# A change to a kernel

A Trainium2 kernel in Tile for eight cores. Each change is traced through the code before it is run; then its result is given, and at the end why.

## The inputs

From the reference program:

~~~python
D_MODEL = 2048
BATCH = 1
SEQ = 256
DEPTH = 1
PLE_DIM = 256
EPS = 1e-6
SSM_EXPAND = 2
D_INNER = SSM_EXPAND * D_MODEL
SSM_HEAD_DIM = 64
SSM_HEADS = D_INNER // SSM_HEAD_DIM
SSM_GROUPS = 8
HEADS_PER_GROUP = SSM_HEADS // SSM_GROUPS
D_STATE = 128
CONV_WIDTH = 4
CHUNK = 128
CONV_DIM = D_INNER + 2 * SSM_GROUPS * D_STATE
D_POOL = D_MODEL
POOL_WINDOWS = (2, 4, 8, 16)
POOL_GROUPS = len(POOL_WINDOWS)
POOL_GROUP_DIM = D_POOL // POOL_GROUPS
D_FF = ((8 * D_MODEL // 3 + 255) // 256) * 256
IN_PROJ_DIM = D_INNER + CONV_DIM + SSM_HEADS + D_POOL + 2 * D_MODEL
kernel_name = "hybrid_ssd_pool_gated_block"
_drawn_inputs = setup_float32
def setup_float32(seed: int = 0) -> dict:
    key = jax.random.key(0)
    ks = jax.random.split(key, 24)
    f32 = jnp.float32
    def nrm(k, shape, scale):
        return jax.random.normal(k, shape, f32) * scale
    def gain(k, shape):
        return 1.0 + 0.1 * jax.random.normal(k, shape, f32)
    dt0 = jnp.exp(jax.random.uniform(ks[5], (DEPTH, SSM_HEADS), f32, math.log(1e-3), math.log(1e-1)))
    dt_bias = dt0 + jnp.log(-jnp.expm1(-dt0))
    a_log = jnp.log(jax.random.uniform(ks[6], (DEPTH, SSM_HEADS), f32, 1.0, 16.0))
    return {
        "x": nrm(ks[0], (BATCH, SEQ, D_MODEL), 1.0),
        "p": nrm(ks[1], (DEPTH, BATCH, SEQ, PLE_DIM), 1.0),
        "w_in": nrm(ks[2], (DEPTH, D_MODEL, IN_PROJ_DIM), D_MODEL ** -0.5),
        "conv_w": nrm(ks[3], (DEPTH, CONV_WIDTH, CONV_DIM), CONV_WIDTH ** -0.5),
        "conv_b": nrm(ks[4], (DEPTH, CONV_DIM), 0.02),
        "dt_bias": dt_bias,
        "a_log": a_log,
        "d_skip": gain(ks[7], (DEPTH, SSM_HEADS)),
        "ssm_norm_g": gain(ks[8], (DEPTH, D_INNER)),
        "w_ssm_out": nrm(ks[9], (DEPTH, D_INNER, D_MODEL), D_INNER ** -0.5),
        "w_pool_grp": nrm(ks[10], (DEPTH, POOL_GROUPS, POOL_GROUP_DIM, POOL_GROUP_DIM), POOL_GROUP_DIM ** -0.5),
        "pool_scale": gain(ks[11], (DEPTH, D_POOL)),
        "w_pool_out": nrm(ks[12], (DEPTH, D_POOL, D_MODEL), D_POOL ** -0.5),
        "w_mix_out": nrm(ks[13], (DEPTH, D_MODEL, D_MODEL), D_MODEL ** -0.5),
        "g_pre_mix": gain(ks[14], (DEPTH, D_MODEL)),
        "g_post_mix": gain(ks[15], (DEPTH, D_MODEL)),
        "g_pre_ffn": gain(ks[16], (DEPTH, D_MODEL)),
        "g_post_ffn": gain(ks[17], (DEPTH, D_MODEL)),
        "w_ffn_in": nrm(ks[18], (DEPTH, D_MODEL, 2 * D_FF), D_MODEL ** -0.5),
        "w_ffn_out": nrm(ks[19], (DEPTH, D_FF, D_MODEL), D_FF ** -0.5),
        "w_ple_proj": nrm(ks[20], (DEPTH, PLE_DIM, D_MODEL), PLE_DIM ** -0.5),
        "w_ple_gate": nrm(ks[21], (DEPTH, D_MODEL, D_MODEL), D_MODEL ** -0.5),
    }
def setup_float32(seed=0):
    import zlib
    import numpy as np
    out = dict(_drawn_inputs(seed))
    spreads = {}
    factors = {'conv_b': 3.431}
    for name, (base, spread) in spreads.items():
        noise = np.random.default_rng([zlib.crc32(name.encode()), seed]).standard_normal(out[name].shape)
        drawn = base * np.exp(spread * noise) if base else spread * noise
        out[name] = __import__('jax').numpy.asarray(drawn.astype(out[name].dtype))
    for name, factor in factors.items():
        out[name] = (out[name] * factor).astype(out[name].dtype)
    return out
def setup_inputs():
    return {k: jnp.asarray(v).astype(jnp.bfloat16) for k, v in setup_float32(0).items()}
~~~

## The kernel

This version passes the check below. Parts that the changes do not touch are left out, as marked.

~~~python
import ml_dtypes
import numpy as np
import concourse.bass as bass
from concourse import mybir
BF = mybir.dt.bfloat16
F32 = mybir.dt.float32
ALU = mybir.AluOpType
ACT = mybir.ActivationFunctionType
ENG = mybir.EngineType
GROUPS = [list(range(8))]
EPS = 1e-6
NEG = -1.0e30
# ... lines 13 to 22 left out
def pool_matrices():
    t = np.arange(256)[None, :]
    s = np.arange(256)[:, None]
    ms = []
    for w in (2, 4, 8, 16):
        m = ((s <= t) & (s > t - w)) / np.minimum(t + 1, w).astype(np.float64)
        m = m - (s == t)
        ms.append(m)
    return np.stack(ms).astype(np.float32).astype(ml_dtypes.bfloat16)
def kernel(tc, ins, outs):
    nc = tc.nc
    out = outs[0]
    ds = bass.ds
    x = ins["x"][0]
    with (
        tc.sbuf_pool(name="cst", bufs=1) as cst,
        tc.sbuf_pool(name="wts", bufs=1) as wts,
        tc.sbuf_pool(name="act", bufs=1) as act,
        tc.sbuf_pool(name="tmp", bufs=2) as tmp,
        tc.psum_pool(name="psa", bufs=1) as psa,
        tc.manual_schedule(engines={ENG.PE, ENG.Activation, ENG.DVE, ENG.SP}),
    ):
        rA = act.tile([128, 4096], BF, name="rA")
# ... lines 46 to 66 stand in the diff
        pat = {"ag": dict(repeat="R p f -> S p R f"), "a2a": dict(rearrange="R p S f -> S p R f")}[kind]
        inc = cc.remote_dma_broadcast_einops(dst_t, src_ap, remote_sem=s, **pat)
        cc.wait_inc(s, inc, acquire=[dst_t])
    def mmtile(shape, dt=F32, name="mm"):
        return psa.tile(shape, dt, name=name, tag="mm", bufs=4)
    def sptile(shape, dt=F32, name="sp"):
        return psa.tile(shape, dt, name=name, tag="sp", bufs=2)
    def cptile(shape, dt=F32, name="cp"):
        return psa.tile(shape, dt, name=name, tag="cp", bufs=2)
    def k1(shape, dt, name):
        return tmp.tile(shape, dt, name=name, tag="k1", bufs=7)
    def k2(shape, dt, name):
        return tmp.tile(shape, dt, name=name, tag="k2", bufs=7)
    def k4(shape, dt, name):
        return tmp.tile(shape, dt, name=name, tag="k4", bufs=3)
    def region(t, i, n):
        return t[:, i * 8 * n:(i + 1) * 8 * n].rearrange("p (r f) -> p r f", r=8)
    pall = region(W, 0, 1024)
# ... lines 85 to 94 stand in the diff
    onef = cst.tile([128, 128], F32, name="onef")
    msk = cst.tile([128, 128], BF, name="msk")
    sel = cst.tile([72, 8, 128], BF, name="sel")
    epst = cst.tile([128, 1], F32, name="epst")
# ... lines 99 to 110 stand in the diff
    G.affine_select(msk[:], msk[:], pattern=[[1, 128]], compare_op=ALU.is_ge, fill=NEG,
                    base=0, channel_multiplier=-1)
    G.memset(sel[:], 0.0)
    for q in range(3):
        s_ = sel[32 * q:32 * q + 8]
        G.memset(s_, 1.0)
        G.affine_select(s_, s_, pattern=[[-1, 8], [0, 128]], compare_op=ALU.is_equal, fill=0.0,
# ... lines 118 to 127 stand in the diff
        step = min(width, 256)
        for i in range(0, width, step):
            sync.dma_start(out=t[:, :, i:i + step], in_=w_in[:, :, ds(pid * width + (base + i), step)])
# ... lines 131 to 153 stand in the diff
    w_b, w_c = w_bc[:, 0], w_bc[:, 1]
    w_u = load_in("w_u", 10304, 256)
    mtab = nc.inline_tensor(pool_matrices(), name="pool_windows")
    m_sb = cst.tile([128, 2, 256], BF, name="m_sb")
    sync.dma_start(
        out=m_sb[:],
        in_=mtab[:].rearrange("g (a p) t -> g p a t", p=128)[ds(pid // 2, 1)].rearrange("g p a t -> (g p) a t"),
    )
    w_grp = wts.tile([128, 2, 512], BF, name="w_grp")
    sync.dma_start(
        out=w_grp[:],
        in_=ins["w_pool_grp"][0].rearrange("g (h c p) d -> (g h) p c d", h=2, p=128)[ds(pid, 1)]
        .rearrange("g p c d -> (g p) c d"),
    )
# ... lines 168 to 173 stand in the diff
        tc.add_manual_dep(ld.ins, name, SYNC, reason="pace")
    def paced(dst, src):
        ld = sync.dma_start(out=dst, in_=src)
        if len(chain) >= 3:
            pace_after(ld, chain[-3])
# ... lines 179 to 186 stand in the diff
    sync.dma_start(out=pt[:], in_=ins["p"][0, 0].rearrange("(a p) k -> p a k", p=128))
    w_po = wts.tile([128, 16, 256], BF, name="w_po", tag="w_bc")
    pov = ins["w_pool_out"][0].rearrange("(c p) n -> p c n", p=128)
    for i in range(2):
        paced(w_po[:, 8 * i:8 * i + 8], pov[:, 8 * i:8 * i + 8])
    w_so = wts.tile([128, 32, 256], BF, name="w_so", tag="w_x")
    sov = ins["w_ssm_out"][0].rearrange("(c p) n -> p c n", p=128)
    for i in range(4):
        paced(w_so[:, 8 * i:8 * i + 8], sov[:, 8 * i:8 * i + 8])
    w_mx = wts.tile([128, 2, 2048], BF, name="w_mx", tag="w_u")
    mxv = ins["w_mix_out"][0].rearrange("(c p) n -> p c n", p=128)
    for i in range(2):
        paced(w_mx[:, i], mxv[:, i])
    w_f = W[:].rearrange("p (c n) -> p c n", c=16)
    fv = ins["w_ffn_in"][0].rearrange("(c p) n -> p c n", p=128)
    def load_f(cuts):
        for lo, hi in zip(cuts, cuts[1:]):
            ks = slice(lo, hi)
            paced(w_f[:, ks, 0:704], fv[:, ks, ds(pid * 704, 704)])
# ... lines 206 to 212 stand in the diff
    w_pg = wts.tile([128, 16, 256], BF, name="w_pg", tag="w_gp")
    def load_fo(after):
        for i in range(4):
            ld = paced(w_o1[:, i], fo[128 * i:128 * i + 128, :])
            if i == 0:
                pace_after(ld, after)
        paced(w_o2[:, 0], fo[512:640, :])
        paced(w_o2[0:64, 1], fo[640:704, :])
        V.memset(w_o2[64:128, 1], 0.0)
    def load_pg(after):
        pgv = ins["w_ple_gate"][0].rearrange("(c p) n -> p c n", p=128)
        for i in range(2):
            ld = paced(w_pg[:, 8 * i:8 * i + 8], pgv[:, 8 * i:8 * i + 8])
            if i == 0:
                pace_after(ld, after)
    def rsq(dst, src, scale, lname):
        l = tmp.tile(list(dst.shape), F32, name=lname)
        A.activation(l[:], src, ACT.Ln, scale=scale, bias=epst[:])
        A.activation(dst, l[:], ACT.Exp, scale=-0.5)
    def sigmoid(e, src):
        A.activation(e, src, ACT.Exp, scale=-1.0)
        A.activation(e, e, ACT.Ln, bias=1.0)
        A.activation(e, e, ACT.Exp, scale=-1.0)
# ... lines 236 to 242 stand in the diff
    g_pre = act.tile([128, 16], F32, name="g_pre")
    V.tensor_copy(g_pre[:], gps_[:])
    ss = act.tile([128, 4], F32, name="ss")
    sst = act.tile([128, 2], F32, name="sst")
    rx = act.tile([128, 2], F32, name="rx")
    junk = k4([128, 2, 1024], BF, "junk")
    xn = k4([128, 2048], BF, "xn0"), k4([128, 2048], BF, "xn1")
    for a in range(2):
        A.activation(junk[:, 0], xt[:, a, 0:1024], ACT.Square, accum_out=ss[:, 2 * a:2 * a + 1])
        V.scalar_tensor_tensor(junk[:, 1], xt[:, a, 1024:2048], 1.0, xt[:, a, 1024:2048], op0=ALU.mult,
                               op1=ALU.mult, accum_out=ss[:, 2 * a + 1:2 * a + 2])
        V.tensor_tensor(sst[:, a:a + 1], ss[:, 2 * a:2 * a + 1], ss[:, 2 * a + 1:2 * a + 2], ALU.add)
# ... lines 255 to 261 stand in the diff
        for g4 in range(4):
            for c in range(4):
                k = 4 * g4 + c
                T.transpose(tps[g4][:, c, tk], xn[a][:, k * 128:(k + 1) * 128], idb[:])
        for g4 in range(4):
            if (a, g4) in ((0, 1), (0, 3), (1, 1)):
                for c in range(4):
                    k = 4 * g4 + c
                    A.activation(gx[:, k, tk], tps[g4][:, c, tk], ACT.Copy, scale=g_pre[:, k:k + 1])
            else:
                V.tensor_tensor(gx[:, 4 * g4:4 * g4 + 4, tk], tps[g4][:, :, tk],
                                g_pre[:, 4 * g4:4 * g4 + 4].unsqueeze(2).to_broadcast([128, 4, 128]), ALU.mult)
    def proj(ps, w, c0):
        for k in range(16):
            T.matmul(ps, lhsT=w[:, k, c0:c0 + 128], rhs=gx[:, k], start=k == 0, stop=k == 15)
    px = [mmtile([128, 2, 256], name="pj")]
    proj(px[0][:, 0], w_x, 0)
    dps = cptile([128, 2, 8], name="dps")
    for a in range(2):
        for k in range(16):
            T.matmul(dps[:, a], lhsT=gx[:, k, a * 128:(a + 1) * 128], rhs=w_dt[:, k], start=k == 0, stop=k == 15)
    ab = act.tile([128, 8], F32, name="ab")
    A.activation(ab[:], hp[:, 1, :], ACT.Exp)
    dv = act.tile([128, 2, 8], F32, name="dv")
    V.tensor_tensor(dv[:], dps[:], hp[:, 0, :].unsqueeze(1).to_broadcast([128, 2, 8]), ALU.add)
    da = act.tile([128, 2, 8], F32, name="da")
    A.activation(da[:], dv[:], ACT.Abs)
    A.activation(da[:], da[:], ACT.Exp, scale=-1.0)
    A.activation(da[:], da[:], ACT.Ln, bias=1.0)
    dt = act.tile([128, 2, 8], F32, name="dt")
    V.scalar_tensor_tensor(dt[:], dv[:], 0.0, da[:], op0=ALU.max, op1=ALU.add)
    dta = act.tile([128, 2, 8], F32, name="dta")
    V.scalar_tensor_tensor(dta[:], dt[:], -1.0, ab[:].unsqueeze(1).to_broadcast([128, 2, 8]), op0=ALU.mult,
                           op1=ALU.mult)
    cv = act.tile([128, 6, 256], BF, name="cv")
    accs = {}
    def conv_taps(ch, ps):
        wk = ([pc[:, 4 * k + ch:4 * k + ch + 1] for k in range(4)] if ch < 4 else
              [pc[:, 16 + 4 * (ch - 4) + k:17 + 4 * (ch - 4) + k] for k in range(4)])
        acc = k1([128, 256], F32, "acc")
        accs[ch] = acc
        A.activation(acc[:], ps, ACT.Identity, scale=wk[3], bias=pc[:, 24 + ch:25 + ch])
        for s in (1, 2, 3):
            V.scalar_tensor_tensor(acc[:, s:256], ps[:, 0:256 - s], wk[3 - s], acc[:, s:256],
                                   op0=ALU.mult, op1=ALU.add)
    def conv_silu(ch):
# ... lines 308 to 324 stand in the diff
    cum = k1([8, 256], F32, "cum")
    V.tensor_tensor_scan(cum[:], one8[:], cps[:], 0.0, ALU.mult, ALU.add)
    c1 = k1([8, 256], F32, "c1")
    c2 = k1([8, 256], F32, "c2")
    hi1 = k1([8, 256], BF, "hi1")
    V.tensor_copy(spl[0:8], cum[:])
    V.tensor_tensor(c1[:], cum[:], spl[0:8], ALU.subtract)
    V.tensor_copy(hi1[:], c1[:])
# ... lines 333 to 338 stand in the diff
        ps = cptile([128, 2, 256], name="cum0")
        for q in range(2):
            h = 2 * hh + q
            T.matmul(ps[:, q], lhsT=sel[:, h], rhs=spl[:], start=True, stop=False, skip_group_check=True)
            T.matmul(ps[:, q, 0:128], lhsT=idb[:], rhs=msk[:], start=False, stop=True, skip_group_check=True)
        for q in range(2):
            h = 2 * hh + q
            A.activation(dec0[:, h], ps[:, q], ACT.Exp, bias=ncum[:, 0, h:h + 1])
    def decay1(hh):
        ps = cptile([128, 4, 128], name="cum1")
        for q in range(4):
            h = 4 * hh + q
            T.matmul(ps[:, q], lhsT=sel[:, h], rhs=spl[:, 128:256], start=True, stop=False)
            T.matmul(ps[:, q], lhsT=idb[:], rhs=msk[:], start=False, stop=True)
        for q in range(4):
            h = 4 * hh + q
# ... lines 355 to 394 stand in the diff
        sigmoid(e[:], ps[:])
# ... lines 396 to 401 stand in the diff
                 skip_group_check=True)
        T.matmul(plp[:, c, 128:256], lhsT=ut[:, 1, c * 128:(c + 1) * 128], rhs=m_sb[:, 1, 128:256],
# ... lines 404 to 425 stand in the diff
    xtp = sptile([128, 2, 512], BF, name="xtp")
    for a in range(2):
        for c in range(4):
            T.transpose(xtp[:, a, c * 128:(c + 1) * 128], cv[:, c, a * 128:(a + 1) * 128], idb[:])
    xdt = k2([128, 2, 8, 64], BF, "xdt")
# ... lines 431 to 438 stand in the diff
    for a in range(2):
        tk = slice(128 * a, 128 * a + 128)
        ps = sptile([128, 4, 128], name="yps")
        yps.append(ps)
        for c in range(4):
            T.matmul(ps[:, c], lhsT=dg[:, c], rhs=cv[:, c, tk], start=c == 0, stop=False, skip_group_check=True)
        for c in range(4):
            for hh in range(2):
                h = 2 * c + hh
                pr = slice(64 * hh, 64 * hh + 64)
                T.matmul(ps[pr, c], lhsT=xdt[:, 0, h], rhs=dec0[:, h, tk], start=False, stop=a == 0,
                         skip_group_check=True)
                if a == 1:
                    T.matmul(ps[pr, c], lhsT=xdt[:, 1, h], rhs=dec1[:, h], start=False, stop=True,
                             skip_group_check=True)
# ... lines 454 to 460 stand in the diff
        ysq.append(q)
    def ynorm(a):
        ps = cptile([128, 128], name="yss")
        for c in range(4):
            T.matmul(ps[:], lhsT=oneb[:], rhs=ysq[a][:, c], start=c == 0, stop=c == 3)
        ry = k1([128, 128], F32, "ry")
# ... lines 467 to 474 stand in the diff
        e = k2([128, 2, 256], F32, nm)
        for q in range(2):
            proj(ps[:, q], w, 128 * q)
            yield
        sigmoid(e[:], ps[:])
        eg.append(e)
        yield
    g1 = gate(w_gp, "egp")
    next(g1)
    ynorm(0)
# ... lines 485 to 492 stand in the diff
        for g in range(4):
            V.tensor_tensor(pv[:, g, 0, :, tk], pv[:, g, 0, :, tk], pv[:, g, 1, :, tk], ALU.add)
    pairsum(0)
# ... lines 496 to 525 stand in the diff
            V.tensor_copy(o, i)
    m1s = []
    def pool_out(h):
        tk = slice(128 * h, 128 * h + 128)
        ps = mmtile([128, 2, 128], name="pop")
        for q in range(2):
            for k in range(16):
                T.matmul(ps[:, q], lhsT=w_po[:, k, q * 128:(q + 1) * 128], rhs=pv[:, k // 4, 0, k % 4, tk],
                         start=k == 0, stop=k == 15)
        m1 = k1([128, 2, 128], F32, "m1")
        mul(m1[:], egp[:, :, tk], ps[:])
        m1s.append(m1)
    def ssm_mix(h, fill=()):
        fill = iter(fill)
# ... lines 540 to 606 stand in the diff
    pool_out(0)
    pairsum(1)
    ssm_mix(0)
    pool_out(1)
# ... lines 611 to 617 stand in the diff
    def ffn_in(h, fill=()):
        fill = iter(fill)
        hv = ha[h].rearrange("p r (c t) -> p c r t", t=16)
        hid = hids[h]
        for m in range(6):
            gps = mmtile([128, 2, 128], name="gup")
            for q in range(2 if m < 5 else 1):
                c0 = 128 * m if q == 0 else 768 + 128 * m
                for k in KO:
                    T.matmul(gps[:, q], lhsT=w_f[:, k, c0:c0 + 128], rhs=hv[:, k], start=k == KO[0],
                             stop=k == KO[-1])
            if m > 0:
                next(fill, None)
            n = 128 if m < 5 else 64
            e = tmp.tile([128, 128], F32, name="fe")
            sigmoid(e[0:n], gps[0:n, 0])
# ... lines 634 to 705 stand in the diff
~~~

## The check

Each version is built for the chip and then run in the instruction-level simulator with its race detector on. The run must end, and the outputs must be finite and agree with the reference within bounds. A version can fail by a data race, a semaphore race, a deadlock, NaN or inf, wrong values, a read of memory that it has not written, or a refusal by the build. The simulator fills memory that was never written with NaN and refuses most reads of bytes that still belong to an earlier tile. Tile gives a tile its slot at its first write; tiles of one tag take their slots in the order in which the code first writes them, while other ready work may be reordered; a deadlock over slots is found when the kernel is built.

## Change 1, to the kernel above

~~~diff
--- before.py
+++ after.py
@@ -46,21 +46,19 @@
         rB = act.tile([128, 4096], BF, name="rB")
         rC = act.tile([128, 8192], BF, name="rC")
         W = act.tile([128, 16 * 1408], BF, name="W")
-        xt = rA[:].rearrange("p (a n) -> p a n", a=2)
+        xt = W[:, 12288:16384].rearrange("p (a n) -> p a n", a=2)
         gpr = act.tile([16, 128], BF, name="gpr")
         nc.scalar.dma_start(out=gpr[:], in_=ins["g_pre_mix"][0].rearrange("(c p) -> c p", p=128))
         for a in range(2):
             for i in range(2):
                 nc.sync.dma_start(out=xt[:, a, 1024 * i:1024 * i + 1024],
                                   in_=x[a * 128:(a + 1) * 128, 1024 * i:1024 * i + 1024])
-        pid = nc.sync.partition_id()
-        pid_v = nc.vector.partition_id()
-        pid_a = nc.scalar.partition_id()
         shared = [rA[:], rB[:], rC[:], W[:, 0:8192]]
-        with tc.collective(replica_groups=GROUPS, shared_outs=shared, sems=13) as cc:
-            body(tc, nc, ins, out, ds, pid, pid_v, pid_a, cst, wts, act, tmp, psa, rA, rB, rC, W, xt, gpr, cc)
-def body(tc, nc, ins, out, ds, pid, pid_v, pid_a, cst, wts, act, tmp, psa, rA, rB, rC, W, xt, gpr, cc):
-    V, A, T = nc.vector, nc.scalar, nc.tensor
+        with tc.collective(replica_groups=GROUPS, shared_outs=shared, sems=16) as cc:
+            body(tc, nc, ins, out, ds, cst, wts, act, tmp, psa, rA, rB, rC, W, xt, gpr, cc)
+def body(tc, nc, ins, out, ds, cst, wts, act, tmp, psa, rA, rB, rC, W, xt, gpr, cc):
+    V, A, T, G = nc.vector, nc.scalar, nc.tensor, nc.gpsimd
+    A.preload_act_table_set("natural_log_exp_and_others")
     sem = iter(cc.sems)
     def xchg(dst_t, src_ap, kind):
         s = next(sem)
@@ -85,10 +83,6 @@
     yall = [region(rC, h, 512) for h in range(2)]
     rm = [region(rA, h, 256) for h in range(2)]
     ha = [region(rB, h, 256) for h in range(2)]
-    rf = [region(rC, h, 256) for h in range(2)]
-    xa = [region(rC, 2 + h, 256) for h in range(2)]
-    og = [region(rA, h, 256) for h in range(2)]
-    G = nc.gpsimd
     idf = cst.tile([128, 128], F32, name="idf")
     idb = cst.tile([128, 128], BF, name="idb")
     oneb = cst.tile([128, 128], BF, name="oneb")
@@ -99,12 +93,26 @@
     V.memset(oneb[:], 1.0)
     V.memset(epst[:], EPS)
     V.memset(onef[:], 1.0)
+    G.affine_select(idb[:], oneb[:], pattern=[[-1, 128]], compare_op=ALU.is_equal, fill=0.0,
+                    base=0, channel_multiplier=1)
+    pidg = G.partition_id()
+    prm = act.tile([30, 128], BF, name="prm")
+    prn = act.tile([56, 128], BF, name="prn")
+    hp = act.tile([128, 3, 8], BF, name="hp")
+    cw = ins["conv_w"][0]
+    cb_ = ins["conv_b"][0]
+    for i, nm in enumerate(("dt_bias", "a_log")):
+        G.dma_start(out=hp[:, i, :], in_=ins[nm][0][ds(pidg * 8, 8)].partition_broadcast(128))
+    G.dma_start(out=prm[0:16, :].rearrange("(k c) p -> k c p", k=4),
+                in_=cw[:, ds(pidg * 512, 512)].rearrange("k (c p) -> k c p", p=128))
+    for i in range(2):
+        G.dma_start(out=prm[16 + 4 * i:20 + 4 * i, :], in_=cw[:, ds(pidg * 128 + 4096 + 1024 * i, 128)])
+    G.dma_start(out=prm[24:28, :], in_=cb_[ds(pidg * 512, 512)].rearrange("(c p) -> c p", p=128))
+    G.dma_start(out=prm[28:30, :], in_=cb_[4096:6144].rearrange("(b n) -> b n", b=2)[:, ds(pidg * 128, 128)])
     spl = act.tile([72, 256], BF, name="spl")
     V.memset(spl[:], 0.0)
     one8 = act.tile([8, 256], F32, name="one8")
     V.memset(one8[:], 1.0)
-    G.affine_select(idb[:], oneb[:], pattern=[[-1, 128]], compare_op=ALU.is_equal, fill=0.0,
-                    base=0, channel_multiplier=1)
     G.affine_select(idf[:], onef[:], pattern=[[-1, 128]], compare_op=ALU.is_equal, fill=0.0,
                     base=0, channel_multiplier=1)
     G.memset(msk[:], 0.0)
@@ -118,10 +126,7 @@
                         base=0, channel_multiplier=1)
     sync = nc.sync
     x = ins["x"][0]
-    hp = act.tile([128, 3, 8], BF, name="hp")
-    for i, nm in enumerate(("dt_bias", "a_log")):
-        A.dma_start(out=hp[:, i, :], in_=ins[nm][0][ds(pid_a * 8, 8)].partition_broadcast(128))
-    A.preload_act_table_set("natural_log_exp_and_others")
+    pid = sync.partition_id()
     w_in = ins["w_in"][0].rearrange("(c p) n -> p c n", p=128)
     def load_in(name, base, width, tag=None):
         t = wts.tile([128, 16, width], BF, name=name, tag=tag or name)
@@ -131,23 +136,6 @@
         return t
     w_dt = load_in("w_dt", 10240, 8)
     w_x = load_in("w_x", 4096, 512)
-    prm = act.tile([86, 128], BF, name="prm")
-    cw = ins["conv_w"][0]
-    cb_ = ins["conv_b"][0]
-    def prow(r0, n, src):
-        sync.dma_start(out=prm[r0:r0 + n, :], in_=src)
-    for k in range(4):
-        prow(4 * k, 4, cw[k, ds(pid * 512, 512)].rearrange("(c p) -> c p", p=128))
-    prow(24, 4, cb_[ds(pid * 512, 512)].rearrange("(c p) -> c p", p=128))
-    for i in range(2):
-        prow(16 + 4 * i, 4, cw[:, ds(pid * 128 + 4096 + 1024 * i, 128)])
-    prow(28, 2, cb_[4096:6144].rearrange("(b n) -> b n", b=2)[:, ds(pid * 128, 128)])
-    prow(30, 4, ins["ssm_norm_g"][0][ds(pid * 512, 512)].rearrange("(c p) -> c p", p=128))
-    prow(34, 4, ins["pool_scale"][0].rearrange("(g n) -> g n", g=4)[ds(pid // 2, 1), :]
-         .rearrange("g (c p) -> (g c) p", p=128))
-    for i, nm in enumerate(("g_post_mix", "g_pre_ffn", "g_post_ffn")):
-        prow(38 + 16 * i, 16, ins[nm][0].rearrange("(c p) -> c p", p=128))
-    sync.dma_start(out=hp[:, 2, :], in_=ins["d_skip"][0][ds(pid * 8, 8)].partition_broadcast(128))
     w_bc = wts.tile([128, 2, 16, 128], BF, name="w_bc")
     for i in range(2):
         sync.dma_start(out=w_bc[:, i], in_=w_in[:, :, ds(pid * 128 + 8192 + 1024 * i, 128)])
@@ -168,6 +156,14 @@
     w_z = load_in("w_z", 0, 512)
     w_gp = load_in("w_gp", 14400, 256)
     w_gs = load_in("w_gs", 12352, 256)
+    def prow(r0, n, src):
+        sync.dma_start(out=prn[r0:r0 + n, :], in_=src)
+    prow(0, 4, ins["ssm_norm_g"][0][ds(pid * 512, 512)].rearrange("(c p) -> c p", p=128))
+    prow(4, 4, ins["pool_scale"][0].rearrange("(g n) -> g n", g=4)[ds(pid // 2, 1), :]
+         .rearrange("g (c p) -> (g c) p", p=128))
+    for i, nm in enumerate(("g_post_mix", "g_pre_ffn", "g_post_ffn")):
+        prow(8 + 16 * i, 16, ins[nm][0].rearrange("(c p) -> c p", p=128))
+    sync.dma_start(out=hp[:, 2, :], in_=ins["d_skip"][0][ds(pid * 8, 8)].partition_broadcast(128))
     chain = []
     SYNC = mybir.DependencyInfo(mybir.DependencyClass.Sync, mybir.DependencyReason.DATA)
     def pace_after(ld, name):
@@ -179,8 +175,8 @@
         chain.append(ld.ins.name)
         return ld
     xm = k4([32, 2048], BF, "xm")
-    for h in range(2):
-        sync.dma_start(out=xm[16 * h:16 * h + 16, :], in_=x[ds(pid * 16 + 128 * h, 16), :])
+    for r0, n, base in ((0, 16, 0), (16, 8, 128), (24, 8, 192)):
+        sync.dma_start(out=xm[r0:r0 + n, :], in_=x[ds(pid * n + base, n), :])
     w_pp = wts.tile([128, 2, 256], BF, name="w_pp")
     sync.dma_start(out=w_pp[:], in_=ins["w_ple_proj"][0].rearrange("(c p) n -> p c n", p=128))
     pt = act.tile([128, 2, 256], BF, name="pt")
@@ -206,7 +202,7 @@
             paced(w_f[:, ks, 768:1408], fv[:, ks, ds(pid * 704 + 5632, 640)])
         ks = slice(cuts[0], cuts[-1])
         paced(w_f[:, ks, 704:768], fv[:, ks, ds(pid * 704 + 5632 + 640, 64)])
-    load_f((6, 8, 11, 14, 16))
+    load_f((9, 11, 13, 16))
     fo = ins["w_ffn_out"][0]
     w_o1 = wts.tile([128, 4, 2048], BF, name="w_o1", tag="w_z")
     w_o2 = wts.tile([128, 2, 2048], BF, name="w_o2", tag="w_gs")
@@ -236,7 +232,7 @@
     def mul(dst, a, b):
         V.tensor_tensor(dst, a, b, ALU.mult)
     wm = sptile([128, 128], name="wm")
-    for i in range(75):
+    for i in range(60):
         T.matmul(wm[:], lhsT=oneb[:], rhs=oneb[:], start=True, stop=True)
     gps_ = cptile([128, 16], BF, name="gpps")
     T.transpose(gps_[:], gpr[:], idb[0:16, 0:16])
@@ -255,7 +251,7 @@
         rsq(rx[:, a:a + 1], sst[:, a:a + 1], 1.0 / 2048, f"l{a}")
     for a in range(2):
         V.tensor_scalar(xn[a][:], xt[:, a], rx[:, a:a + 1], None, op0=ALU.mult)
-    gx = rB[:].rearrange("p (c t) -> p c t", c=16)
+    gx = W[:, 8192:12288].rearrange("p (c t) -> p c t", c=16)
     tps = [mmtile([128, 4, 256], BF, name="tp") for _ in range(4)]
     for a in range(2):
         tk = slice(128 * a, 128 * a + 128)
@@ -308,17 +304,11 @@
         e = k1([128, 256], F32, "ce")
         sigmoid(e[:], accs[ch][:])
         mul(cv[:, ch], e[:], accs[ch][:])
-    pps = cptile([128, 86], BF, name="pps")
-    T.transpose(pps[:], prm[:], idb[0:86, 0:86])
-    pc = act.tile([128, 86], F32, name="pc")
+    proj(px[0][:, 1], w_x, 128)
+    pps = cptile([128, 30], BF, name="pps")
+    T.transpose(pps[:], prm[:], idb[0:30, 0:30])
+    pc = act.tile([128, 30], F32, name="pc")
     V.tensor_copy(pc[:], pps[:])
-    G_POST, G_FPRE, G_FPOST = (pc[:, 38 + 16 * i:54 + 16 * i] for i in range(3))
-    dcol = act.tile([128, 4], F32, name="dcol")
-    V.tensor_copy(dcol[0:64, :], hp[0:64, 2, 0::2])
-    V.tensor_copy(dcol[64:128, :], hp[64:128, 2, 1::2])
-    dg = act.tile([128, 4, 128], BF, name="dg")
-    proj(px[0][:, 1], w_x, 128)
-    conv_taps(0, px[0][:, 0])
     cps = cptile([8, 256], name="cps")
     for a in range(2):
         T.transpose(cps[:, a * 128:(a + 1) * 128], dta[:, a], idf[:])
@@ -333,6 +323,7 @@
     V.tensor_copy(spl[32:40], c1[:])
     V.tensor_tensor(c2[:], c1[:], hi1[:], ALU.subtract)
     V.tensor_copy(spl[64:72], c2[:])
+    conv_taps(0, px[0][:, 0])
     dec0 = k4([128, 8, 256], BF, "dec0")
     dec1 = k2([128, 8, 128], BF, "dec1")
     def decay0(hh):
@@ -355,40 +346,39 @@
             A.activation(dec1[:, h], ps[:, q], ACT.Exp, bias=ncum[:, 1, h:h + 1])
     px.append(mmtile([128, 2, 256], name="pj"))
     proj(px[1][:, 0], w_x, 256)
-    conv_taps(1, px[0][:, 1])
     nps = cptile([128, 2, 8], name="nps")
     for a in range(2):
         T.transpose(nps[:, a], cum[:, a * 128:(a + 1) * 128], idf[0:8, 0:8])
     ncum = act.tile([128, 2, 8], F32, name="ncum")
     V.tensor_scalar(ncum[:], nps[:], -1.0, None, op0=ALU.mult)
+    conv_taps(1, px[0][:, 1])
+    proj(px[1][:, 1], w_x, 384)
     decay0(0)
-    proj(px[1][:, 1], w_x, 384)
     conv_silu(0)
+    conv_taps(2, px[1][:, 0])
     conv_silu(1)
-    conv_taps(2, px[1][:, 0])
-    decay0(1)
     px.append(mmtile([128, 2, 256], name="pj"))
     proj(px[2][:, 0], w_b, 0)
     conv_taps(3, px[1][:, 1])
-    decay0(2)
+    decay0(1)
     conv_silu(2)
     proj(px[2][:, 1], w_c, 0)
     conv_taps(4, px[2][:, 0])
-    decay0(3)
+    decay0(2)
     conv_silu(3)
     conv_taps(5, px[2][:, 1])
     ups = mmtile([128, 2, 256], name="ups")
+    ut = k1([128, 2, 256], BF, "ut")
     for a in range(2):
         for k in range(16):
             T.matmul(ups[:, a], lhsT=gx[:, k, a * 128:(a + 1) * 128], rhs=w_u[:, k], start=k == 0, stop=k == 15)
         if a == 0:
-            decay1(0)
+            decay0(3)
             conv_silu(4)
         else:
-            decay1(1)
+            A.copy(ut[:], ups[:])
+            decay1(0)
             conv_silu(5)
-    ut = k1([128, 2, 256], BF, "ut")
-    A.copy(ut[:], ups[:])
     sz = k2([128, 4, 256], BF, "sz")
     def zsilu(i, ps):
         e = k2([128, 2, 256], F32, "ze")
@@ -396,6 +386,18 @@
         mul(sz[:, 2 * i:2 * i + 2], e[:], ps[:])
     pz = [mmtile([128, 2, 256], name="pj")]
     proj(pz[0][:, 0], w_z, 0)
+    ppn = cptile([128, 56], BF, name="ppn")
+    T.transpose(ppn[:], prn[:], idb[0:56, 0:56])
+    pn = act.tile([128, 56], F32, name="pn")
+    V.tensor_copy(pn[:], ppn[:])
+    G_POST, G_FPRE, G_FPOST = (pn[:, 8 + 16 * i:24 + 16 * i] for i in range(3))
+    dcol = act.tile([128, 4], F32, name="dcol")
+    V.tensor_copy(dcol[0:64, :], hp[0:64, 2, 0::2])
+    V.tensor_copy(dcol[64:128, :], hp[64:128, 2, 1::2])
+    dg = act.tile([128, 4, 128], BF, name="dg")
+    for c in range(4):
+        V.tensor_scalar(dg[:, c], idb[:], dcol[:, c:c + 1], None, op0=ALU.mult)
+    decay1(1)
     plp = sptile([128, 2, 256], name="plp")
     for c in range(2):
         T.matmul(plp[:, c], lhsT=ut[:, 0, c * 128:(c + 1) * 128], rhs=m_sb[:, 0], start=True, stop=False,
@@ -404,22 +406,22 @@
                  start=False, stop=True, skip_group_check=True)
     pld = k1([128, 2, 256], BF, "pld")
     A.copy(pld[:], plp[:])
+    proj(pz[0][:, 1], w_z, 128)
     cbp = sptile([128, 384], name="cbp")
     T.matmul(cbp[:, 0:256], lhsT=cv[:, 4, 0:128], rhs=cv[:, 5, :], start=True, stop=True)
     T.matmul(cbp[:, 256:384], lhsT=cv[:, 4, 128:256], rhs=cv[:, 5, 128:256], start=True, stop=True)
     cbs = k1([128, 384], BF, "cbs")
     V.tensor_copy(cbs[:], cbp[:])
-    V.tensor_tensor(dec0[:], dec0[:], cbs[:, 0:256].unsqueeze(1).to_broadcast([128, 8, 256]), ALU.mult)
-    V.tensor_tensor(dec1[:], dec1[:], cbs[:, 256:384].unsqueeze(1).to_broadcast([128, 8, 128]), ALU.mult)
-    proj(pz[0][:, 1], w_z, 128)
     psrc = k2([128, 4, 256], BF, "psrc")
     pmx = [sptile([128, 2, 256], name="pmx") for _ in range(2)]
     for d in range(4):
         for c in range(2):
             T.matmul(pmx[d // 2][:, d % 2], lhsT=w_grp[:, c, d * 128:(d + 1) * 128], rhs=pld[:, c],
                      start=c == 0, stop=c == 1)
-        A.activation(psrc[:, d], pmx[d // 2][:, d % 2], ACT.Copy, scale=pc[:, 34 + d:35 + d])
+        A.activation(psrc[:, d], pmx[d // 2][:, d % 2], ACT.Copy, scale=pn[:, 4 + d:5 + d])
     xchg(pall, psrc[:].rearrange("p d t -> p (d t)"), "ag")
+    V.tensor_tensor(dec0[:], dec0[:], cbs[:, 0:256].unsqueeze(1).to_broadcast([128, 8, 256]), ALU.mult)
+    V.tensor_tensor(dec1[:], dec1[:], cbs[:, 256:384].unsqueeze(1).to_broadcast([128, 8, 128]), ALU.mult)
     zsilu(0, pz[0])
     pz.append(mmtile([128, 2, 256], name="pj"))
     proj(pz[1][:, 0], w_z, 256)
@@ -431,8 +433,6 @@
     V.tensor_tensor(
         xdt[:].rearrange("p a h q -> p (a h) q"), xtp[:].rearrange("p a (h q) -> p (a h) q", q=64),
         dt[:].rearrange("p a h -> p (a h)").unsqueeze(2).to_broadcast([128, 16, 64]), ALU.mult)
-    for c in range(4):
-        V.tensor_scalar(dg[:, c], idb[:], dcol[:, c:c + 1], None, op0=ALU.mult)
     proj(pz[1][:, 1], w_z, 384)
     zsilu(1, pz[1])
     yps = []
@@ -454,7 +454,7 @@
     y2, ysq = [], []
     for a in range(2):
         t = k2([128, 4, 128], F32, "y2")
-        V.tensor_tensor(t[:], yps[a][:], sz[:, :, 128 * a:128 * a + 128], ALU.mult)
+        mul(t[:], yps[a][:], sz[:, :, 128 * a:128 * a + 128])
         y2.append(t)
         q = k1([128, 4, 128], BF, "ysq")
         A.activation(q[:], t[:], ACT.Square)
@@ -467,8 +467,14 @@
         rsq(ry[:], ps[:], 1.0 / 512, "ly")
         ysrc = k1([128, 4, 128], BF, "ysrc")
         for c in range(4):
-            V.scalar_tensor_tensor(ysrc[:, c], y2[a][:, c], pc[:, 30 + c:31 + c], ry[:], op0=ALU.mult, op1=ALU.mult)
+            V.scalar_tensor_tensor(ysrc[:, c], y2[a][:, c], pn[:, c:c + 1], ry[:], op0=ALU.mult, op1=ALU.mult)
         xchg(yall[a], ysrc[:].rearrange("p d t -> p (d t)"), "ag")
+    ptp = cptile([128, 2, 256], BF, name="ptp")
+    for c in range(2):
+        for a in range(2):
+            T.transpose(ptp[:, c, a * 128:(a + 1) * 128], pt[:, a, c * 128:(c + 1) * 128], idb[:])
+    ptt = k1([128, 2, 256], BF, "ptt")
+    V.tensor_copy(ptt[:], ptp[:])
     eg = []
     def gate(w, nm):
         ps = mmtile([128, 2, 256], name="pj")
@@ -485,8 +491,14 @@
     next(g1)
     ynorm(1)
     next(g1)
+    load_f((6, 9))
     g2 = gate(w_gs, "egs")
     next(g2)
+    xmp = cptile([128, 16, 32], BF, name="xmp")
+    for c in range(16):
+        T.transpose(xmp[:, c], xm[:, c * 128:(c + 1) * 128], idb[0:32, 0:32])
+    xmt = act.tile([128, 16, 32], F32, name="xmt")
+    A.copy(xmt[:], xmp[:])
     pv = pall.rearrange("p (g two) (d t) -> p g two d t", two=2, t=256)
     def pairsum(h):
         tk = slice(128 * h, 128 * h + 128)
@@ -496,30 +508,18 @@
     next(g2)
     next(g2)
     egp, egs = eg
-    xmp = sptile([128, 16, 32], BF, name="xmp")
-    for c in range(16):
-        T.transpose(xmp[:, c], xm[:, c * 128:(c + 1) * 128], idb[0:32, 0:32])
-    xmt = act.tile([128, 16, 32], F32, name="xmt")
-    A.copy(xmt[:], xmp[:])
-    ptp = sptile([128, 2, 256], BF, name="ptp")
-    for c in range(2):
-        for a in range(2):
-            T.transpose(ptp[:, c, a * 128:(a + 1) * 128], pt[:, a, c * 128:(c + 1) * 128], idb[:])
-    ptt = k1([128, 2, 256], BF, "ptt")
-    A.copy(ptt[:], ptp[:])
     ple = act.tile([128, 2, 256], F32, name="ple")
-    pep = sptile([128, 2, 256], name="pep")
+    pep = cptile([128, 2, 256], name="pep")
     for q in range(2):
         for k in range(2):
             T.matmul(pep[:, q], lhsT=w_pp[:, k, q * 128:(q + 1) * 128], rhs=ptt[:, k], start=k == 0, stop=k == 1)
-    A.copy(ple[:, :, 0:128], pep[:, :, 0:128])
-    A.activation(ple[:, :, 128:256], pep[:, :, 128:256], ACT.Copy, scale=0.5)
+    A.activation(ple[:], pep[:], ACT.Copy, scale=0.5)
     mg = act.tile([128, 2, 256], BF, name="mg")
-    def scatter_src(nm):
-        return k4([128, 8, 16, 16], BF, nm)
-    def evac_scatter(dst_, c0, ps, eng):
+    def scatter_src(nm, tn=16):
+        return k4([128, 8, 16, tn], BF, nm)
+    def evac_scatter(dst_, c0, ps, eng, tn=16):
         o = dst_[:].rearrange("p s c t -> p c s t")[:, c0:c0 + 4]
-        i = ps[:].rearrange("p c (s t) -> p c s t", t=16)
+        i = ps[:].rearrange("p c (s t) -> p c s t", t=tn)
         if eng == 0:
             A.copy(o, i)
         else:
@@ -540,67 +540,70 @@
         tk = slice(128 * h, 128 * h + 128)
         ya = yall[h].rearrange("p r (c t) -> p (r c) t", t=128)
         ps = mmtile([128, 2, 128], name="sop")
+        m2 = k1([128, 2, 128], F32, "m2")
         for q in range(2):
             for k in range(32):
                 T.matmul(ps[:, q], lhsT=w_so[:, k, q * 128:(q + 1) * 128], rhs=ya[:, k], start=k == 0, stop=k == 31)
-            if q == 0:
-                next(fill, None)
-        m2 = k1([128, 2, 128], F32, "m2")
-        mul(m2[:], egs[:, :, tk], ps[:])
-        V.tensor_tensor(mg[:, :, tk], m2[:], m1s[h][:], ALU.add)
-        next(fill, None)
+                if (q, k) in ((0, 31), (1, 19)):
+                    next(fill, None)
+            mul(m2[:, q], egs[:, q, tk], ps[:, q])
+            o, i0, i1 = mg[:, q, tk], m2[:, q], m1s[h][:, q]
+            if h == 1:
+                o = o.rearrange("p (s j t) -> p j s t", j=2, t=8)
+                i0 = i0.rearrange("p (j s t) -> p j s t", j=2, t=8)
+                i1 = i1.rearrange("p (j s t) -> p j s t", j=2, t=8)
+            V.tensor_tensor(o, i0, i1, ALU.add)
         src = scatter_src("ms")
         for c4 in range(4):
             pm = mmtile([128, 4, 128], name="mxp")
-            for q in range(4):
+            order = [(q, k) for k in range(2) for q in range(4)]
+            for q, k in order:
                 n = 4 * c4 + q
-                for k in range(2):
-                    T.matmul(pm[:, q], lhsT=w_mx[:, k, n * 128:(n + 1) * 128], rhs=mg[:, k, tk],
-                             start=k == 0, stop=k == 1)
+                T.matmul(pm[:, q], lhsT=w_mx[:, k, n * 128:(n + 1) * 128], rhs=mg[:, k, tk],
+                         start=q == 0 and k == 0, stop=k == 1, skip_group_check=True)
             evac_scatter(src, 4 * c4, pm, c4 % 2)
-            if c4 == 1:
-                next(fill, None)
+            next(fill, None)
         xchg(rm[h], src[:].rearrange("p s c t -> p s (c t)"), "a2a")
-    def b16(r):
-        return r[:].unsqueeze(1).to_broadcast([128, 16, 16])
-    def gb(g):
-        return g.unsqueeze(2).to_broadcast([128, 16, 16])
-    def sumsq(src_ap, nm):
-        sq = tmp.tile([128, 16, 16], BF, name=nm + "q", tag="sq")
+    def bt(r, tn):
+        return r[:].unsqueeze(1).to_broadcast([128, 16, tn])
+    def gb(g, tn):
+        return g.unsqueeze(2).to_broadcast([128, 16, tn])
+    def sumsq(src_ap, nm, tn):
+        sq = tmp.tile([128, 16, tn], BF, name=nm + "q", tag="sq")
         A.activation(sq[:], src_ap, ACT.Square)
         return sq
-    def rms(sq, nm):
-        ps = cptile([128, 16], name=nm + "s")
+    def rms(sq, nm, tn):
+        ps = cptile([128, tn], name=nm + "s")
         for c in range(16):
             T.matmul(ps[:], lhsT=oneb[:], rhs=sq[:, c], start=c == 0, stop=c == 15)
-        r = tmp.tile([128, 16], F32, name="rs")
+        r = tmp.tile([128, tn], F32, name="rs", tag="rs")
         rsq(r[:], ps[:], 1.0 / 2048, "ls")
         return r
-    def partials(recv, nm):
-        ps = sptile([128, 16, 16], name=nm + "p")
+    def partials(recv, nm, tn):
+        ps = sptile([128, 16, tn], name=nm + "p")
         for r in range(8):
             T.matmul(ps[:].rearrange("p c t -> p (c t)"), lhsT=idb[:], rhs=recv[:, r], start=r == 0, stop=r == 7)
         return ps
     x1 = []
     marks = {}
     def mix_in(h):
-        ps = partials(rm[h], f"mx{h}")
-        sq = sumsq(ps[:], f"mx{h}")
+        ps = partials(rm[h], f"mx{h}", 16)
+        sq = sumsq(ps[:], f"mx{h}", 16)
         t = k1([128, 16, 16], F32, "mxt")
-        V.tensor_tensor(t[:], ps[:], gb(G_POST), ALU.mult)
+        V.tensor_tensor(t[:], ps[:], gb(G_POST, 16), ALU.mult)
         yield
-        r1 = rms(sq, f"mx{h}")
-        V.tensor_tensor(t[:], t[:], b16(r1), ALU.mult)
+        r1 = rms(sq, f"mx{h}", 16)
+        V.tensor_tensor(t[:], t[:], bt(r1, 16), ALU.mult)
         o = act.tile([128, 16, 16], F32, name=f"x1{h}")
         V.tensor_tensor(o[:], t[:], xmt[:, :, 16 * h:16 * h + 16], ALU.add)
         x1.append(o)
-        sq = sumsq(o[:], f"fq{h}")
+        sq = sumsq(o[:], f"fq{h}", 16)
         t2 = k1([128, 16, 16], F32, "hg")
-        V.tensor_tensor(t2[:], o[:], gb(G_FPRE), ALU.mult)
+        V.tensor_tensor(t2[:], o[:], gb(G_FPRE, 16), ALU.mult)
         yield
-        r2 = rms(sq, f"fq{h}")
-        hs = tmp.tile([128, 16, 16], BF, name="hs")
-        i = V.tensor_tensor(hs[:], t2[:], b16(r2), ALU.mult)
+        r2 = rms(sq, f"fq{h}", 16)
+        hs = tmp.tile([128, 16, 16], BF, name="hs", tag="hs")
+        i = V.tensor_tensor(hs[:], t2[:], bt(r2, 16), ALU.mult)
         marks[h] = i.ins.name
         xchg(ha[h], hs[:].rearrange("p c t -> p (c t)"), "ag")
         yield
@@ -611,7 +614,7 @@
     load_f((0, 3, 6))
     ssm_mix(1, mix_in(0))
     load_fo(marks[0])
-    KO = list(range(6, 16)) + list(range(6))
+    KO = list(range(9, 16)) + list(range(6, 9)) + list(range(6))
     hids = [act.tile([128, 6, 128], BF, name=f"hid{h}") for h in range(2)]
     for h in range(2):
         V.memset(hids[h][64:128, 5], 0.0)
@@ -634,72 +637,94 @@
             sg = tmp.tile([128, 128], F32, name="sg")
             mul(sg[0:n], e[0:n], gps[0:n, 0])
             u = gps[:, 1] if m < 5 else gps[64:128, 0]
-            V.tensor_tensor(hid[0:n, m], sg[0:n], u, ALU.mult)
-    def ffn_out(h, fill=()):
+            mul(hid[0:n, m], sg[0:n], u)
+    parts = ((0, 0, 16), (1, 0, 8), (1, 8, 8))
+    rf, xa, og = [], [], []
+    for i, (h, t0, tn) in enumerate(parts):
+        off = (0, 2048, 3072)[i]
+        n = 16 * tn
+        rf.append(rC[:, off:off + 8 * n].rearrange("p (r f) -> p r f", r=8))
+        xa.append(rC[:, 4096 + off:4096 + off + 8 * n].rearrange("p (r f) -> p r f", r=8))
+        oo = (0, 2048, 2048)[i]
+        og.append((rA if i < 2 else rB)[0:8 * tn, oo:oo + 2048].rearrange("p (r f) -> p r f", r=8))
+    def ffn_out(p, fill=()):
+        h, t0, tn = parts[p]
         fill = iter(fill)
         hid = hids[h]
-        src = scatter_src("fs")
+        src = scatter_src("fs", tn)
         for c4 in range(4):
-            pm = mmtile([128, 4, 128], name="fop")
+            pm = mmtile([128, 4, 8 * tn], name="fop")
             for q in range(4):
                 n = 4 * c4 + q
                 for k in range(6):
                     w = w_o1[:, k] if k < 4 else w_o2[:, k - 4]
-                    T.matmul(pm[:, q], lhsT=w[:, n * 128:(n + 1) * 128], rhs=hid[:, k], start=k == 0, stop=k == 5)
-            evac_scatter(src, 4 * c4, pm, c4 % 2)
-            if c4 > 0:
-                next(fill, None)
-        xchg(rf[h], src[:].rearrange("p s c t -> p s (c t)"), "a2a")
-    def ffn_norm(h):
-        ps = partials(rf[h], f"ff{h}")
-        sq = sumsq(ps[:], f"ff{h}")
-        t = k1([128, 16, 16], F32, "fft")
-        V.tensor_tensor(t[:], ps[:], gb(G_FPOST), ALU.mult)
+                    rhs = hid[:, k].rearrange("p (r t) -> p r t", t=16)[:, :, t0:t0 + tn]
+                    T.matmul(pm[:, q], lhsT=w[:, n * 128:(n + 1) * 128], rhs=rhs, start=k == 0, stop=k == 5)
+            evac_scatter(src, 4 * c4, pm, c4 % 2, tn)
+            next(fill, None)
+        xchg(rf[p], src[:].rearrange("p s c t -> p s (c t)"), "a2a")
+    def ffn_norm(p):
+        h, t0, tn = parts[p]
+        ps = partials(rf[p], f"ff{p}", tn)
+        sq = sumsq(ps[:], f"ff{p}", tn)
+        t = k1([128, 16, tn], F32, "fft")
+        V.tensor_tensor(t[:], ps[:], gb(G_FPOST, tn), ALU.mult)
         yield
-        r = rms(sq, f"ff{h}")
-        V.tensor_tensor(t[:], t[:], b16(r), ALU.mult)
-        o = tmp.tile([128, 16, 16], BF, name="hs")
-        V.tensor_tensor(o[:], t[:], x1[h][:], ALU.add)
-        xchg(xa[h], o[:].rearrange("p c t -> p (c t)"), "ag")
+        r = rms(sq, f"ff{p}", tn)
+        V.tensor_tensor(t[:], t[:], bt(r, tn), ALU.mult)
+        o = tmp.tile([128, 16, tn], BF, name="xo", tag="hs")
+        V.tensor_tensor(o[:], t[:], x1[h][:, :, t0:t0 + tn], ALU.add)
+        xchg(xa[p], o[:].rearrange("p c t -> p (c t)"), "ag")
         yield
-    def final(h, fill=()):
+    pid_v = V.partition_id()
+    def final(p, fill=(), tanh=True):
+        h, t0, tn = parts[p]
+        n = 8 * tn
+        base = 128 * h + n * (p == 2)
         fill = iter(fill)
-        xv = xa[h].rearrange("p r (c t) -> p c r t", t=16)
-        gps = mmtile([128, 2, 128], name="pgp")
-        xc = tmp.tile([128, 2, 8, 16], BF, name="xc")
+        xv = xa[p].rearrange("p r (c t) -> p c r t", t=tn)
+        gps = mmtile([128, 2, n], name="pgp")
+        xc = tmp.tile([128, 2, 8, tn], BF, name="xc")
         V.tensor_copy(xc[:], xv[:, ds(pid_v * 2, 2)])
-        ot = tmp.tile([128, 2, 128], BF, name="ott")
-        th = k1([128, 2, 128], F32, "th")
-        xp = sptile([128, 256], BF, name="xp")
-        os_ = tmp.tile([128, 256], BF, name="os_")
+        ot = tmp.tile([128, 2, n], BF, name="ott")
+        th = k1([128, 2, n], F32, "th")
+        xp = sptile([n, 256], BF, name="xp")
+        os_ = tmp.tile([n, 256], BF, name="os_")
         for q in range(2):
             for k in range(16):
                 T.matmul(gps[:, q], lhsT=w_pg[:, k, q * 128:(q + 1) * 128], rhs=xv[:, k], start=k == 0, stop=k == 15)
             next(fill, None)
-            if h == 0:
+            pl = ple[:, q, base:base + n]
+            if tanh:
+                A.activation(th[:, q], gps[:, q], ACT.Tanh, scale=0.5)
+                V.scalar_tensor_tensor(th[:, q], th[:, q], 1.0, pl, op0=ALU.add, op1=ALU.mult)
+            else:
                 sigmoid(th[:, q], gps[:, q])
-                mul(th[:, q], th[:, q], ple[:, q, 128 * h:128 * h + 128])
-            else:
-                A.activation(th[:, q], gps[:, q], ACT.Tanh, scale=0.5)
-                V.scalar_tensor_tensor(th[:, q], th[:, q], 1.0, ple[:, q, 128 * h:128 * h + 128], op0=ALU.add,
-                                       op1=ALU.mult)
+                V.scalar_tensor_tensor(th[:, q], th[:, q], 2.0, pl, op0=ALU.mult, op1=ALU.mult)
             V.tensor_tensor(ot[:, q], th[:, q], xc[:, q].rearrange("p r t -> p (r t)"), ALU.add)
         for q in range(2):
             T.transpose(xp[:, q * 128:(q + 1) * 128], ot[:, q], idb[:])
         A.copy(os_[:], xp[:])
-        xchg(og[h], os_[:], "ag")
-    def store(h):
-        nc.sync.dma_start(out=out[0, 128 * h:128 * h + 128, :], in_=og[h].rearrange("p r n -> p (r n)"))
+        xchg(og[p], os_[:], "ag")
+    def store(p):
+        h, t0, tn = parts[p]
+        base = 128 * h + 8 * tn * (p == 2)
+        nc.sync.dma_start(out=out[0, base:base + 8 * tn, :], in_=og[p].rearrange("p r n -> p (r n)"))
     ffn_in(0, mix_in(1))
     load_pg(marks[1])
     ffn_in(1)
     ffn_out(0)
-    f0 = ffn_norm(0)
-    ffn_out(1, f0)
-    f1 = ffn_norm(1)
-    final(0, f1)
-    next(f1, None)
+    ffn_out(1)
+    f0, f1, f2 = (ffn_norm(p) for p in range(3))
+    next(f0)
+    ffn_out(2, f0)
+    next(f1)
+    final(0, f1, tanh=False)
+    next(f2)
+    next(f2)
     A.preload_act_table_set("exp_and_others")
     store(0)
     final(1)
     store(1)
+    final(2)
+    store(2)
~~~

### Trace

1. Hunks in diff order.
- `xt` moves from `rA` to `W[:, 12288:16384]`; `sems` goes from 13 to 16; the partition ids move into the body; the activation table preload moves up.
- The region lists `rf`, `xa`, `og` are dropped here and rebuilt later as `parts`.
- The `dt_bias` and `a_log` loads for `hp` and the parameter loads for `prm` (now 30 rows) move to the GpSimd queue; new `prn` (56 rows) is loaded on SP after `w_gs`.
- `xm` is loaded in three pieces.
- The early `load_f` cuts become `(9, 11, 13, 16)`; warm-up matmuls fall from 75 to 60.
- `gx` moves from `rB` to `W[:, 8192:12288]`.
- Conv, decay, `ut`, `dg` and `pn` instructions are reordered; `ptp`, `xmp`, `pep` move to tag `cp`.
- `load_f((6, 9))` is added between the two gates.
- `ssm_mix` changes its accumulation order and the `mg` layout; the helpers take `tn`; the FFN output has three parts; the end sequence and `KO` change.

2. Semaphores. Calls of `xchg`: pool 1, `ynorm` 2, `ssm_mix` 2, `mix_in` 2, `ffn_out` 3, `ffn_norm` 3, `final` 3. The sum is 16, equal to `sems=16`. The earlier count was 1+2+2+2+2+2+2 = 13, equal to its constant. This closes.

3. Parameters. `prm` rows 0-15 (taps), 16-23 (two fours), 24-27 and 28-29 (biases) fill all 30, and `pc` columns reach 24+5 = 29. `prn` rows 0-3, 4-7, then 8, 24 and 40 with 16 rows each end at 56. `pn` reads `c`, `4 + d` and `8 + 16 * i`, which match. `hp[:, 2]` is loaded on SP before `dcol` reads it. `sel`, `msk` and `idb` are still written before use. This closes.

4. `W` as weights: `w_f = W[:].rearrange("p (c n) -> p c n", c=16)` gives row k the columns 1408k to 1408k+1408.
- k=6: 8448 to 9856. k=8: 11264 to 12672.
- k=9: 12672 to 14080. k=11: 15488 to 16896. k=15 ends at 22528.
- `xt[:, 0]` is 12288 to 14336 and `xt[:, 1]` is 14336 to 16384. `gx` is 8192 to 12288.
So rows 9 to 11 lie over `xt`, and rows 6 to 8 lie over nearly all of `gx` and the first 384 columns of `xt`.

5. Question: are the reads of `xt` traced before the early `load_f`? The call `load_f((9, 11, 13, 16))` stands directly after the definition, before `fo = ins["w_ffn_out"][0]`. The first printed reads of `xt` come later: `A.activation(junk[:, 0], xt[:, a, 0:1024], ACT.Square, ...)`, then `V.scalar_tensor_tensor(junk[:, 1], ...)`, then `V.tensor_scalar(xn[a][:], xt[:, a], ...)`. Therefore the access history of `W` is: x loaded, weights written over it, norm reads. The norm reads take a read-after-write dependence on the weight DMAs. Taken alone, that would mean normalising weights instead of x.

6. When can those weight DMAs issue? They are `paced` on `sync`, and SP is among the engines of `tc.manual_schedule`, so SP keeps code order. Ahead of them stand:
- `paced(w_po...)`, where `w_po` has tag `w_bc`;
- `paced(w_so...)`, tag `w_x`;
- `paced(w_mx...)`, tag `w_u`.
Pool `wts` has `bufs=1`, so the first write of `w_po` needs `w_bc` released, that is, all its readers done. Those are `proj(px[2][:, 0], w_b, 0)` and `proj(px[2][:, 1], w_c, 0)`. `w_so` needs the `w_x` projections, and `w_mx` needs the `ups` matmuls on `w_u`. Each `load_f` transfer also waits on `chain[-3]`: the first piece, for example, on the last `w_so` piece.

7. Following the cycle:
- The ACT square on `xt[:, 0]` (columns 12288 to 13312) waits for the `w_f` row 9 load.
- That load stands behind `w_po` on SP, whose slot waits for `proj(..., w_b, 0)`.
- That projection reads `gx[:, k]`, which is written from `tps`, the transposes of `xn`.
- `xn` is `xt` times `rx`, and `rx` comes from the ACT square.
The square waits on itself. In the earlier version `xt` was in `rA`, which `load_f` does not write, so the norm needed no weight DMA and the chain was open.

8. Could reordering break it? SP, PE, ACT and DVE are all in manual order, and the edges are data and slot edges. Even a free SP would leave the `chain[-3]` waits, which tie `load_f` to `w_so` and `w_mx`, themselves slot-bound to projections over `gx`. No order satisfies it. The lines around `pace_after` cannot move the norm reads ahead of the call, since both printed places fix the order.

9. Second place: `load_f((6, 9))` follows the last `next(g1)` and precedes `g2 = gate(w_gs, "egs")`. `gate` runs `proj(ps[:, q], w, 128 * q)` over `gx[:, k]`. After that load, `gx` chunks 1 to 15 (8448 to 12288) hold `w_ffn_in` values, so `egs` would be computed from weights: finite and wrong. This is a separate value fault, reached only if the kernel runs.

10. Other places, briefly.
- `ssm_mix` uses `start=q == 0 and k == 0` on one full bank (4×128 fp32 = 2 KiB). The Trainium skill's PSUM page says the first matmul clears the bits of the whole bank in the quadrants it writes, so q=1..3 at k=0 overwrite and k=1 adds. This closes.
- For h=1 the `mg` token index becomes (s, j, t). The half-split, 8 tokens per core in each half, matches the three-piece `xm` (bases 128 and 192) and `base = 128 * h + n * (p == 2)`. This closes.
- `rf` and `xa` spans in `rC`: 0-2048, 2048-3072, 3072-4096, and the same plus 4096. They are disjoint. `og` uses `rA` for parts 0 and 1 and `rB[0:64, 2048:4096]` for part 2; these are disjoint too.
- `ple` is scaled by 0.5 throughout, and the sigmoid path multiplies by 2.0. This closes.

11. Weighing. The cycle of steps 5 to 7 needs only printed lines, holds on every schedule, and comes before any output exists; a deadlock over slots is found when the kernel is built. The overwrite of `gx` before the second gate ranks behind it as wrong values, and so would the clobbered `xt` if the cycle were somehow not formed. The forecast is a deadlock, with wrong values as the alternative.

Verdict before the run: it deadlocks (chance of passing: 4 in 100).

### Result

The version deadlocked.

~~~text
concourse.bass_interp.DeadlockException: Deadlock detected!
Tile w_po_201 (needed by I-202, InstDMACopy from kernel.py::172) is waiting for a slot of tag 'w_bc' of pool 'wts' (bufs=1); all of that tag's slots are held by w_bc_171.
If the tiles on a line above must be live at the same time, raise bufs= for their tag or give some of them another tag.
Core 0, ins I-203, InstDMACopy from kernel.py::172 deadlocked waiting for instruction I-202, InstDMACopy from kernel.py::172 to start in instruction I-203
Core 0, ins I-205, InstDMACopy from kernel.py::172 deadlocked waiting for instruction I-203, InstDMACopy from kernel.py::172 to start in instruction I-205
Core 0, ins I-210, InstDMACopy from kernel.py::172 deadlocked waiting for instruction I-208, InstDMACopy from concourse/kernel
~~~

## Trying a fix

Steps 5 to 7 found it: w_po_201 (I-202) needs the 'w_bc' slot held by w_bc_171, whose projections need the norm of xt; the norm waits for load_f, queued behind w_po. Step 9's second load before the gate reads of gx is the same slip.

~~~diff
--- before.py
+++ after.py
@@ -203,5 +203,4 @@
         ks = slice(cuts[0], cuts[-1])
         paced(w_f[:, ks, 704:768], fv[:, ks, ds(pid * 704 + 5632 + 640, 64)])
-    load_f((9, 11, 13, 16))
     fo = ins["w_ffn_out"][0]
     w_o1 = wts.tile([128, 4, 2048], BF, name="w_o1", tag="w_z")
@@ -252,4 +251,5 @@
     for a in range(2):
         V.tensor_scalar(xn[a][:], xt[:, a], rx[:, a:a + 1], None, op0=ALU.mult)
+    load_f((9, 11, 13, 16))
     gx = W[:, 8192:12288].rearrange("p (c t) -> p c t", c=16)
     tps = [mmtile([128, 4, 256], BF, name="tp") for _ in range(4)]
@@ -492,5 +492,4 @@
     ynorm(1)
     next(g1)
-    load_f((6, 9))
     g2 = gate(w_gs, "egs")
     next(g2)
@@ -508,4 +507,5 @@
     next(g2)
     next(g2)
+    load_f((6, 9))
     egp, egs = eg
     ple = act.tile([128, 2, 256], F32, name="ple")
~~~

Rows 9 to 15 start at column 12672, beyond gx, and are now written after the last printed read of xt. Rows 6 to 8 follow both w_gs projections. Each load keeps its order in the pacing chain and before load_f((0, 3, 6)), so only finished reads gate it. The risk is a later fault that the deadlock hid, in slot counts of k1 or cp, or in the reuse of rB by the third output part; the printed counts close. Chance of passing: 77 in 100.

The patched version read memory that it had not written, or went out of bounds.

~~~text
concourse.bass_interp.WorkerFailure: Worker process crashed during simulation: 1 (exit code 1), 2 (exit code 1), 3 (exit code 1), 4 (exit code 1), 5 (exit code 1), 6 (exit code 1), 8 (exit code 1)
Worker 1 raised ValueError: prm_138: access pattern [[512, 4], [1, 512]] at element offset 0, with 2-byte elements, spans bytes [0, 1024) of each partition, counted from the tensor's first byte there, but the tensor's bytes there are [0, 256). On trn2 a run past the end does not wrap into the next partition: it lands on whatever is allocated after the tensor in the same one. Keep the access inside the tensor, or allocate one tensor that covers the whole range
(The other workers' errors are in this exception's `raised`, and on stderr.)
~~~

### A second try, on top of the first

The first try's cause is borne out: the slot deadlock is gone, and a fault that it hid now shows. Worker 1's message names prm_138. Change 1 loads the 16 tap rows with out=prm[0:16, :].rearrange("(k c) p -> k c p", k=4). In SBUF only dim 0 can move between partitions, as the Trainium skill's SBUF page states. Dim 0 steps four rows of 128 elements, which is the [512, 4] of the message; c and p merge into [1, 512]. That is 512 * 2 = 1024 bytes in each partition, against the 256 bytes of a prm row. The repair must give every destination one partition dimension: one transfer per tap k, into rows 4k to 4k + 3. The other printed loads of prm and prn already have that form.

~~~diff
--- before.py
+++ after.py
@@ -104,6 +104,7 @@
     for i, nm in enumerate(("dt_bias", "a_log")):
         G.dma_start(out=hp[:, i, :], in_=ins[nm][0][ds(pidg * 8, 8)].partition_broadcast(128))
-    G.dma_start(out=prm[0:16, :].rearrange("(k c) p -> k c p", k=4),
-                in_=cw[:, ds(pidg * 512, 512)].rearrange("k (c p) -> k c p", p=128))
+    for k in range(4):
+        G.dma_start(out=prm[4 * k:4 * k + 4, :],
+                    in_=cw[k, ds(pidg * 512, 512)].rearrange("(c p) -> c p", p=128))
     for i in range(2):
         G.dma_start(out=prm[16 + 4 * i:20 + 4 * i, :], in_=cw[:, ds(pidg * 128 + 4096 + 1024 * i, 128)])
~~~

Each destination is now four partitions of 128 elements, inside the 256-byte row, and the row order k then c is the one that conv_taps reads as column 4 * k + ch. The same form stood on the SP queue in the passing version. Three more transfers on the GpSimd queue add no tile and no exchange. What remains is a fault that neither run reached, in the three-part output or the reuse of rA, rB and rC; the printed spans and indices agree. Chance of passing: 77 in 100.

The patched version passed the check.

The runs confirm that the moved loads open the ring and that the tap load was a second fault. The patch cures both for the check; the version was not run on a chip. Neither move of `load_f` was run alone, so no run shows the step 9 fault by itself. "only finished reads gate it" is false: `paced` adds the wait on `chain[-3]`, and SP order holds too.

## Why change 1 failed

Two rules decide the case.

The first comes from the code. A read traced after a write to the same bytes waits for that write, and pool `wts` with `bufs=1` gives `w_po` its place only when the readers of `w_bc` are done. Before the change `xt` lay in `rA`, which `load_f` never writes, so the norm waited for no weight load.

The second comes from the second run's message and the Trainium skill's SBUF page: an SBUF operand takes its partitions from dim 0 alone, and later dims step along the partition. A view that splits the rows of a tile into two dims therefore runs past the row's end. Before the change the taps came in through `prow(4 * k, 4, ...)`, a plain block of four rows for each tap, so this fault could not arise.

On a chip. The build stops while the instructions are being ordered, so no program exists and nothing reaches a chip.

The trace in hindsight. Step 7 decided it, and the first try bears it out: with the early loads traced after the norm, the version ran on into simulation.

Step 3 counts the rows rightly, but its "This closes" is false for the tap load. It checked which rows the transfer was meant to fill and not how `prm[0:16, :].rearrange("(k c) p -> k c p", k=4)` steps through SBUF. The first try missed it as well; the deadlock had hidden it until the second run.

The fault of step 9 is real by the code, but no run showed it alone. The patched version has `load_f((6, 9))` after the third `next(g2)`, so both projections read `gx` before it is overwritten. Its pass agrees with the points that step 10 closes.

To carry over. When a buffer moves into space that a prefetch overwrites, check that its last read is traced before that prefetch, and follow the prefetch's queue and slot waits back to that read. For a DMA into SBUF, also check that no dim after the first steps whole partitions.
